# A change to a kernel

A Trainium2 kernel in raw Bass for eight cores. Each change is traced through the code before it is run; then its result is given, and at the end why.

## The inputs

From the reference program:

~~~python
D_MODEL = 1024
BATCH = 8
SEQ = 2048
DEPTH = 2
DEC_BATCH = 128
DEC_SEQ = 1
PAST_LEN = 8192
PAGE_SIZE = 128
N_A_LAYERS = DEPTH // 2
N_B_LAYERS = DEPTH - N_A_LAYERS
N_DENSE = (DEPTH + 1) // 2
N_MOE = DEPTH // 2
CONV_WIDTH = 31
CONV_CTX = CONV_WIDTH - 1
HEAD_DIM = 64
N_HEADS = D_MODEL // HEAD_DIM
N_KV_HEADS = 4
GROUP = N_HEADS // N_KV_HEADS
WINDOW = 128
BLOCK = WINDOW
D_FF = 2816
N_EXPERTS = 8
TOP_K = 2
D_EXPERT = 3584
PLE_DIM = 256
EPS = 1e-6
kernel_name = 'yoco_conformer_swa_sink_moe_decode_step'
def setup_inputs(seed: int = 0) -> dict:
    key = jax.random.key(seed)
    ks = iter(jax.random.split(key, 64))
    f32 = jnp.float32
    def nrm(shape, scale):
        return jax.random.normal(next(ks), shape, f32) * scale
    def gain(shape):
        return 1.0 + nrm(shape, 0.02)
    qd = N_HEADS * HEAD_DIM
    kvd = N_KV_HEADS * HEAD_DIM
    return {
        'x_prompt': nrm((BATCH, SEQ, D_MODEL), 1.0),
        'x_sample': nrm((DEC_BATCH, DEC_SEQ, D_MODEL), 1.0),
        'state_conv': nrm((N_A_LAYERS, DEC_BATCH, CONV_CTX, D_MODEL), 0.5),
        'cache_k': nrm((DEC_BATCH, WINDOW, N_KV_HEADS, HEAD_DIM), 1.0),
        'cache_v': nrm((DEC_BATCH, WINDOW, N_KV_HEADS, HEAD_DIM), 1.0),
        'p_prompt': nrm((DEPTH, BATCH, SEQ, PLE_DIM), 1.0),
        'p_sample': nrm((DEPTH, DEC_BATCH, DEC_SEQ, PLE_DIM), 1.0),
        'norm_mix': gain((DEPTH, D_MODEL)),
        'norm_ffn': gain((DEPTH, D_MODEL)),
        'norm_ple': gain((DEPTH, D_MODEL)),
        'conv_w_pw1': nrm((N_A_LAYERS, D_MODEL, 2 * D_MODEL), D_MODEL ** -0.5),
        'conv_b_pw1': nrm((N_A_LAYERS, 2 * D_MODEL), 0.02),
        'conv_w_dw': nrm((N_A_LAYERS, CONV_WIDTH, D_MODEL), CONV_WIDTH ** -0.5),
        'conv_b_dw': nrm((N_A_LAYERS, D_MODEL), 0.02),
        'conv_ln_g': gain((N_A_LAYERS, D_MODEL)),
        'conv_ln_b': nrm((N_A_LAYERS, D_MODEL), 0.02),
        'conv_w_pw2': nrm((N_A_LAYERS, D_MODEL, D_MODEL), D_MODEL ** -0.5),
        'conv_b_pw2': nrm((N_A_LAYERS, D_MODEL), 0.02),
        'norm_kv': gain((D_MODEL,)),
        'w_k': nrm((D_MODEL, kvd), D_MODEL ** -0.5),
        'w_v': nrm((D_MODEL, kvd), D_MODEL ** -0.5),
        'k_norm': gain((HEAD_DIM,)),
        'w_q': nrm((N_B_LAYERS, D_MODEL, qd), D_MODEL ** -0.5),
        'q_norm': gain((N_B_LAYERS, HEAD_DIM)),
        'sinks': nrm((N_B_LAYERS, N_HEADS), 0.5),
        'w_o': nrm((N_B_LAYERS, qd, D_MODEL), qd ** -0.5),
        'ffn_w_gate': nrm((N_DENSE, D_MODEL, D_FF), D_MODEL ** -0.5),
        'ffn_w_up': nrm((N_DENSE, D_MODEL, D_FF), D_MODEL ** -0.5),
        'ffn_w_down': nrm((N_DENSE, D_FF, D_MODEL), D_FF ** -0.5),
        'moe_w_router': nrm((N_MOE, D_MODEL, N_EXPERTS), D_MODEL ** -0.5),
        'moe_b_router': nrm((N_MOE, N_EXPERTS), 0.01),
        'moe_w_gate': nrm((N_MOE, N_EXPERTS, D_MODEL, D_EXPERT), D_MODEL ** -0.5),
        'moe_w_up': nrm((N_MOE, N_EXPERTS, D_MODEL, D_EXPERT), D_MODEL ** -0.5),
        'moe_w_down': nrm((N_MOE, N_EXPERTS, D_EXPERT, D_MODEL), D_EXPERT ** -0.5),
        'ple_w_gate': nrm((DEPTH, D_MODEL, D_MODEL), D_MODEL ** -0.5),
        'ple_w_proj': nrm((DEPTH, PLE_DIM, D_MODEL), PLE_DIM ** -0.5),
    }
~~~

## The kernel

This version passes the check below. Parts that the changes do not touch are left out, as marked.

~~~python
import numpy as np
import concourse.bass as bass
import concourse.mybir as mybir
from concourse.bass_utils import run_bass_kernel_spmd
F32 = mybir.dt.float32
BF16 = mybir.dt.bfloat16
I32 = mybir.dt.int32
AF = mybir.ActivationFunctionType
ALU = mybir.AluOpType
AX = mybir.AxisListType
NCORES = 8
D = 1024
SEQ = 2048
NS = 16
NT = SEQ + NS
TT = [(0, 512), (512, 512), (1024, 512), (1536, 512), (2048, NS)]
CT = [(b * 128, 128) for b in range(16)] + [(SEQ, NS)]
DFF = 2816
NFB = DFF // 256
DEX = 3584
NEXP = 8
# ... lines 22 to 29 stand in the diff
    q = np.arange(128)[None, :]
    c[:, C_ID:C_ID + 128] = np.eye(128, dtype=np.float32)
    c[:, C_ONESM:C_ONESM + 128] = 1.0 / 1024.0
    c[:, C_ONES:C_ONES + 128] = 1.0
    c[:, C_MC:C_MC + 512] = np.tile((q >= k).astype(np.float32), (1, 4))
    c[:, C_MP:C_MP + 512] = np.tile((k >= q).astype(np.float32), (1, 4))
    for a in range(4):
# ... lines 37 to 42 stand in the diff
class Res:
    __slots__ = ("w", "rs", "excl")
    def __init__(self, excl=False):
        self.w = None
        self.rs = {}
        self.excl = excl
def rl_(n):
    return [Res() for _ in range(n)]
class Sched:
# ... lines 52 to 57 left out
        self.waited = {e: {} for e in self.E}
# ... lines 59 to 69 left out
        self.waited[e][key] = val
    def deps(self, e, r, w):
        need = {}
        for res in r:
            if res.w is not None:
                k, v = res.w
                if v > need.get(k, 0):
                    need[k] = v
        for res in w:
            if res.w is not None:
                k, v = res.w
                if v > need.get(k, 0):
                    need[k] = v
            for k, v in res.rs.items():
                if v > need.get(k, 0):
                    need[k] = v
        for k, v in need.items():
            if k == "pe" and e == "pe":
                continue
            self.wait(e, k, v)
# ... lines 90 to 97 left out
    def op(self, e, fn, r=(), w=(), after=()):
        xr = [x for x in r if x.excl]
        if xr:
            r = [x for x in r if not x.excl]
            w = list(w) + xr
        self.deps(e, r, list(w) + list(after))
        inst = fn(self.E[e])
        self.cnt[e] += 1
        inst.then_inc(self.semh[e], 1)
        self.mark((e, self.cnt[e]), r, w)
    def dma(self, q, out, in_, sem, r=(), w=(), after=()):
        self._sem(sem)
        self.deps(q, r, list(w) + list(after))
        inst = self.E[q].dma_start(out=out, in_=in_)
        self.cnt[sem] += 16
        inst.then_inc(self.semh[sem], 16)
        self.mark((sem, self.cnt[sem]), r, w)
    def dmam(self, q, out, in_, sem, res, r=(), after=()):
        self._sem(sem)
        self.deps(q, r, list(after))
        inst = self.E[q].dma_start(out=out, in_=in_)
        self.cnt[sem] += 16
        inst.then_inc(self.semh[sem], 16)
        self.mark((sem, self.cnt[sem]), r, [res])
    def idma(self, out, oo, in_, io, sem, r=(), w=(), after=()):
        self._sem(sem)
        self.deps("pool", r, list(w) + list(after))
        inst = self.nc.gpsimd.indirect_dma_start(out=out, out_offset=oo, in_=in_, in_offset=io)
        self.cnt[sem] += 16
        inst.then_inc(self.semh[sem], 16)
        self.mark((sem, self.cnt[sem]), r, w)
    def barrier(self, engines=("pe", "act", "dve", "pool", "sp")):
# ... lines 130 to 134 left out
    def finish(self):
        for k in list(self.semh.keys()):
            if k != "sp":
                self.wait("sp", k, self.cnt[k])
def build():
    nc = bass.Bass("TRN2", target_bir_lowering=False)
    S = Sched(nc)
    def din(name, shape):
        return nc.dram_tensor(name, list(shape), F32, kind="ExternalInput").ap()
    def dout(name, shape):
        return nc.dram_tensor(name, list(shape), F32, kind="ExternalOutput").ap()
    x = din("x", [SEQ, D]); xs = din("xs", [NS, D]); sc = din("sc", [NS, 30, D])
# ... lines 147 to 153 stand in the diff
    ffn_gu = din("ffn_gu", [NFB, 128, 4096]); ffn_dn = din("ffn_dn", [NFB, 128, 2048])
    w_r = din("w_r", [D, 8]); b_r = din("b_r", [1, 8])
    moe_gu = din("moe_gu", [NEXP, 14, 128, 4096]); moe_dn = din("moe_dn", [NEXP, 2, 128, 28 * 512])
    plg = din("plg", [2, 128, 8 * D]); plp = din("plp", [2, 128, 2 * D])
    consts = din("consts", [128, NCONST])
    y = dout("y", [SEQ, D]); ys = dout("ys", [NS, D]); convp = dout("convp", [30, D])
    kp = dout("kp", [128, 256]); vp = dout("vp", [128, 256])
    convs = dout("convs", [NS, 30, D]); ks = dout("ks", [NS, 128, 256]); vs = dout("vs", [NS, 128, 256])
# ... lines 162 to 167 stand in the diff
    ARENA = 212800
    arena = nc.alloc_sbuf_tensor("arena", [128, ARENA // 4], F32)
    def size_of(shape, dt):
        n = 2 if dt == BF16 else 4
        for s_ in shape[1:]:
            n *= s_
        return n
    def view(off, shape, dt=F32, p0=0):
        nb_ = size_of(shape, dt)
        assert off % 4 == 0 and nb_ % 4 == 0 and off + nb_ <= ARENA, (off, nb_)
        ap = arena[p0:p0 + shape[0], off // 4:(off + nb_) // 4]
        if dt != F32:
            ap = ap.bitcast(dt)
        if len(shape) == 3:
            ap = ap.rearrange("p (a b) -> p a b", a=shape[1])
        elif len(shape) == 4:
            ap = ap.rearrange("p (a b c) -> p a b c", a=shape[1], b=shape[2])
        return ap
# ... lines 186 to 194 left out
    banks = [nc.alloc_psum_tensor("pb%d" % i, [128, 512], F32) for i in range(8)]
    b_r_ = [Res(excl=True) for _ in range(8)]
    free = list(range(8))
    def tk():
        return free.pop(0)
    def rl(*bs):
        for b in bs:
            free.append(b)
# ... lines 203 to 221 left out
    def mmgroup(bk, ncols, pairs, r, prow=128):
        def fn(e):
            last = None
            for i, (l, rr) in enumerate(pairs):
                last = e.matmul(banks[bk][0:prow, 0:ncols], l, rr, start=(i == 0), stop=(i == len(pairs) - 1))
            return last
        S.op("pe", fn, r=list(r), w=[b_r_[bk]])
    def wl(dst, src, sem, res, after=()):
        S.dma("pool", dst.rearrange("p (a f) -> p a f", f=2048), src.rearrange("p (a f) -> p a f", f=2048), sem, w=[res], after=after)
    cn = Region(206208, ARENA)
    ident, identb = cn([128, 128]), cn([128, 128], BF16)
# ... lines 233 to 240 stand in the diff
    gk, gq, gkq = cn([128, 64]), cn([128, 64]), cn([128, 64])
    epsc = cn([128, 1])
    mhalf = cn([128, 20])
    const_r, par_r, esb_r, gk_r, mh_r = rl_(5)
    B1A, B1G, BDW, LNG, LNB = 0, 8, 16, 24, 32
    def pcol(i):
        return PT[:, i:i + 1]
    HS = [view(b * 4096, [128, D]) for b in range(17)]
    H_r = rl_(17)
    xnF = view(69632, [128, 8, NT], BF16)
    xnF_r = rl_(17)
# ... lines 252 to 257 left out
    def rms_stat(i, blk, nr, src, junk, r, w, after=()):
# ... lines 259 to 263 left out
    def rms_apply(i, blk, nr, dst, src, gain, r, w, after=()):
        S.op("dve", lambda e: e.scalar_tensor_tensor(out=dst, in0=src, scalar=rsd[i][0:nr, blk:blk + 1], in1=gain[0:nr, :], op0=ALU.mult, op1=ALU.mult),
             r=r + [rsd_r[i][blk]], w=w, after=after)
    def tr8(bk, src, nr, r):
# ... lines 268 to 272 left out
        S.op("pe", fx, r=r + [const_r], w=[b_r_[bk]])
    def tr8_out(bk, nr):
        return bfb(bk)[:, :].rearrange("p (c t) -> p c t", c=8)[:, :, 0:nr]
    def gload(dst, src, sem, res, after=()):
        S.dma("sp", dst, src.to_broadcast([128, D]), sem, w=[res], after=after)
    xnT = view(164224, [128, 8, NT], BF16)
    xnT_r = rl_(17)
    sT, sT_r = xnT, [[Res() for _ in TT] for _ in range(8)]
    cb = [view(t * 16384, [128, 8, 512]) for t in range(4)] + [view(65536, [128, 8, NS])]
    cb_r = [rl_(8) for _ in TT]
# ... lines 283 to 290 stand in the diff
    W2 = view(102656, [128, 8, D], BF16)
    b2hl = view(119040, [2, D], BF16)
    b2t = view(121088, [1, D], BF16)
    gF0 = view(123136, [128, D])
    selbc = view(127232, [128, 4, 128])
    cbb = [view(131328 + i * 1024, [128, 512], BF16) for i in range(2)]
    csq = [view(133376 + i * 1024, [128, 512], BF16) for i in range(2)]
    sq = view(67584, [128, 8, NS], BF16)
    xb0 = [view(135424 + i * 2048, [128, D], BF16) for i in range(2)] + [view(114944 + i * 2048, [128, D], BF16) for i in range(2)]
    selbc_r = Res()
# ... lines 301 to 327 stand in the diff
        S.dma("sp", xst[i][0:nr, :], x[c0:c0 + nr, :] if b < 16 else xs[:, :], "xst%d" % i, w=[xst_r[i]])
    S.dma("sp", ident, consts[:, C_ID:C_ID + 128], "c0", w=[const_r])
    gload(g0, norm_mix[0:1, :], "g0", g0_r)
    for b in range(6):
        load_x(b)
# ... lines 333 to 372 stand in the diff
        S.op("pool", lambda e: e.tensor_scalar(out=gkq, in0=gkq, scalar1=0.125, scalar2=None, op0=ALU.mult), w=[gk_r])
        S.op("pool", lambda e: e.tensor_scalar(out=gq, in0=gq, scalar1=0.125, scalar2=None, op0=ALU.mult), w=[gk_r])
    def norm0(b):
        c0, nr = CT[b]
        i, j = b % 6, b % 4
        rms_stat(0, b, nr, xst[i][0:nr, :], xb0[j][0:nr, :], [xst_r[i]], [xb0_r[j]])
        yield
        rms_apply(0, b, nr, xb0[j][0:nr, :], xst[i][0:nr, :], g0, [xst_r[i], g0_r], [xb0_r[j]])
# ... lines 381 to 383 left out
        bk, = yield from get(1)
# ... lines 385 to 399 left out
    def pw1(c, t):
        s0, n = TT[t]
        W = W1[c % 3]
        bA, bG = tk(), tk()
        xr = xnT_r[4 * t:4 * t + 4] if t < 4 else [xnT_r[16]]
        mmgroup(bG, n, [(W[:, 1, kc, :], xnT[:, kc, s0:s0 + n]) for kc in range(8)], r=[W1_r[c % 3]] + xr)
        mmgroup(bA, n, [(W[:, 0, kc, :], xnT[:, kc, s0:s0 + n]) for kc in range(8)], r=[W1_r[c % 3]] + xr)
        ti = ntmp()
# ... lines 408 to 423 stand in the diff
            bk = tk()
            S.op("pe", lambda e: e.transpose(out=banks[bk][0:nr, 0:128], in_=uu[:, 0:nr], identity=ident), r=[ur, const_r], w=[b_r_[bk]])
            S.op("act", lambda e: e.copy(out=cst[t - 3][0:nr, c * 128:(c + 1) * 128], in_=banks[bk][0:nr, 0:128]), r=[b_r_[bk]], w=[cst_r[t - 3]],
                 after=xst_r if c == 0 else [])
            rl(bk)
            if c == 7:
                if t == 3:
                    S.dma("sp", convp[:, :], cst[0][0:30, :], "cst", r=[cst_r[0]])
                else:
# ... lines 433 to 455 stand in the diff
        S.op("dve", lambda e: e.tensor_scalar(out=cbb[k], in0=banks[bC][:, 0:n], scalar1=pcol(BDW + c), scalar2=None, op0=ALU.add), r=[b_r_[bC], par_r], w=[cbb_r[k]])
        S.op("act", lambda e: e.activation(out=csq[k], in_=banks[bC][:, 0:n], func=AF.Square, bias=pcol(BDW + c)), r=[b_r_[bC], par_r], w=[csq_r[k]])
        rl(bC)
    def stats(c, t):
        k = (c * 4 + t) % 2
        ps = slice(32 * t, 32 * t + 32)
# ... lines 462 to 483 stand in the diff
            tick(norm0(nx))
            nx += 1
        if t == 4:
            while live:
                tick()
# ... lines 489 to 497 stand in the diff
    wl(W2.rearrange("p k f -> p (k f)"), w2p, "w2", W2_r, after=xst_r[3:6] + xb0_r[2:4])
    S.dma("pool", b2hl[0:1, :], b_pw2[:, :], "b2", w=[b2_r])
    gload(gF0, norm_ffn[0:1, :], "gF0", gF0_r)
    b2lo_r = Res()
    for h_ in range(2):
        hs = slice(h_ * 512, h_ * 512 + 512)
        S.dma("sp", b2f, b_pw2[:, hs], "b2f", w=[b2lo_r])
        S.op("pool", lambda e: e.tensor_tensor(out=b2t[:, hs], in0=b2f, in1=b2hl[0:1, hs], op=ALU.subtract), r=[b2_r], w=[b2lo_r])
# ... lines 506 to 511 stand in the diff
        S.op("dve", lambda e: e.reciprocal(out=lnR, in_=lnR), w=[tmp_r[0]])
        S.op("dve", lambda e: e.scalar_tensor_tensor(out=lnN, in0=banks[bkM][:, :], scalar=-1.0, in1=lnR, op0=ALU.mult, op1=ALU.mult),
             r=[b_r_[bkM], tmp_r[0]], w=[tmp_r[1]])
        rl(bkM, bkQ)
    def ln_small():
        n = NS
        C, C_r = cb[4], cb_r[4]
        bM, bQ = tk(), tk()
        S.op("act", lambda e: e.copy(out=sq, in_=C), r=C_r, w=[sq_r])
        mmgroup(bM, n, [(onesm, sq[:, c, :]) for c in range(8)], r=[sq_r, par_r])
        S.op("act", lambda e: e.activation(out=sq, in_=C, func=AF.Square), r=C_r, w=[sq_r])
# ... lines 523 to 532 left out
    def ln_out(t, cs):
        s0, n = TT[t]
# ... lines 535 to 537 left out
    def ln_x(t):
        for b in range(4 * t, min(4 * t + 4, 17)):
            c0, nr = CT[b]
            S.dma("sp", HS[b][0:nr, :], x[c0:c0 + nr, :] if b < 16 else xs[:, :], "hx%d" % b, w=[H_r[b]],
                  after=cb_r[t] + ([pcs_r, usf_r, u30_r, sq_r] if b == 16 else []))
    def LN(t):
# ... lines 544 to 547 left out
        for q4 in range(4):
            cs = slice(q4 * 2, q4 * 2 + 2)
            S.op("dve", lambda e: e.tensor_tensor(out=C[:, cs], in0=C[:, cs], in1=banks[bR][:, :].unsqueeze(1).to_broadcast([128, 2, 512]), op=ALU.mult),
                 r=[b_r_[bR]], w=C_r[cs])
            S.op("dve", lambda e: e.tensor_tensor(out=C[:, cs], in0=C[:, cs], in1=banks[bN][:, :].unsqueeze(1).to_broadcast([128, 2, 512]), op=ALU.add),
                 r=[b_r_[bN]], w=C_r[cs])
            if q4 == 3:
                rl(bR, bN)
            ln_out(t, range(q4 * 2, q4 * 2 + 2))
            yield
# ... lines 558 to 564 stand in the diff
        for half in range(2):
            hs = slice(half * 512, half * 512 + 512)
            bk, = yield from get(1)
            def fn(e):
                last = None
                for kc in range(8):
                    e.matmul(banks[bk][0:nr, :], sT[:, kc, c0:c0 + nr], W2[:, kc, hs], start=(kc == 0), stop=False)
                return e.matmul(banks[bk][0:nr, :], ones_b[0:2, 0:nr], b2hl[:, hs], start=False, stop=True)
            S.op("pe", fn, r=[sT_r[c][t] for c in range(8)] + [W2_r, b2_r, par_r], w=[b_r_[bk]])
            S.op("dve", lambda e: e.tensor_tensor(out=HS[b][0:nr, hs], in0=HS[b][0:nr, hs], in1=banks[bk][0:nr, :], op=ALU.add), r=[b_r_[bk]], w=[H_r[b]])
# ... lines 575 to 581 left out
        bk, = yield from get(1)
# ... lines 583 to 594 left out
    bkM, bkQ = tk(), tk()
    for c in range(8):
        if c + 1 < 8:
            diag(c + 1)
            if c + 3 < 8:
                load_w1(c + 3)
# ... lines 601 to 606 stand in the diff
            if c == 7 and t == 2:
# ... lines 608 to 618 stand in the diff
    def load_set(n):
        i = n % 3
# ... lines 621 to 626 stand in the diff
        tick()
    ln_out(4, range(8))
    ln_x(4)
    for t in range(4):
# ... lines 631 to 639 left out
    def fgu(n, fc, t):
        s0, w = TF[t]
        W, _ = sets[n % 3]
        bA, bB = tk(), tk()
# ... lines 644 to 646 left out
        ti = ntmp()
# ... lines 648 to 651 left out
    def fdn(n, b, half):
        c0, nr = CT[b]
        _, Wd_ = sets[n % 3]
        hs = slice(half * 512, half * 512 + 512)
        bk = tk()
# ... lines 657 to 664 left out
    Wg0_r, Wp0_r, gP0_r, xz_r, yz_r, gKV_r, gM1_r, hd0 = rl_(8)
# ... lines 666 to 671 left out
    for n in range(NFB):
# ... lines 673 to 682 left out
        if n == 1:
            S.op("pool", lambda e: e.memset(xz, 0.0), w=[xz_r], after=allsT)
            for e_ in range(NEXP):
                r0 = e_ * ROWS
# ... lines 687 to 705 left out
    sg = [T3([128, 512]) for _ in range(2)]
# ... lines 707 to 723 left out
    G_OF = {b: i for i, l_ in enumerate(GRP) for b in l_}
# ... lines 725 to 747 left out
    slot = [sm([128, 17], I32) for _ in range(2)]
# ... lines 749 to 754 left out
    HD_r = rl_(17)
    scat_r = []
# ... lines 757 to 760 left out
    for en in ("act", "dve", "pool", "sp"):
# ... lines 762 to 765 left out
    def load_p(li, b, dst, res, sem):
        c0, nr = CT[b]
        S.dma("sp", dst[0:nr, :], pp[li, c0:c0 + nr, :] if b < 16 else psm[li, :, :], sem, w=[res])
    def A1(b):
        c0, nr = CT[b]
# ... lines 771 to 776 left out
        bk, = yield from get(1)
        def fp(e):
# ... lines 779 to 786 left out
        bk, = yield from get(1)
# ... lines 788 to 791 left out
        for half in range(2):
            hs = slice(half * 512, half * 512 + 512)
            bA, bB = yield from get(2)
# ... lines 795 to 802 left out
    def A2(b):
        c0, nr = CT[b]
# ... lines 805 to 811 left out
        bk, = yield from get(1)
# ... lines 813 to 816 left out
        bk, = yield from get(1)
# ... lines 818 to 857 left out
        for pr in range(2):
# ... lines 859 to 875 left out
        bk, = yield from get(1)
# ... lines 877 to 891 left out
    def B1(b):
        i3 = POS[b] % 3
        kbs = [b - 1, b] if b > 0 else [b]
        def scores(g):
            pr, gg = g // 2, g % 2
# ... lines 897 to 931 left out
        bk, = yield from get(1)
# ... lines 933 to 948 left out
    def SK():
        S.dma("pool", Kst, ck[:, :, :].rearrange("s k d -> k s d"), "kst", w=[Kst_r], after=H_r[0:6] + xnt_r[1:7] + HD_r[0:6])
        S.dma("pool", Vst, cv[:, :, :].rearrange("s k d -> k s d"), "vst", w=[Vst_r])
        for _ in range(6):
            yield
        for q4 in range(8):
            bk, = yield from get(1)
            def fx(e):
                last = None
                for k in range(4):
                    idx = q4 * 4 + k
                    s_, pr = idx // 2, idx % 2
# ... lines 961 to 967 left out
    def B1s():
        for en in ("act", "dve"):
# ... lines 970 to 972 left out
        def fs(e):
            last = None
            for s_ in range(NS):
                for g in range(4):
                    pr, gg = g // 2, g % 2
# ... lines 978 to 1003 left out
        def fo(e):
# ... lines 1005 to 1025 left out
    def B2(b):
        c0, nr = CT[b]
# ... lines 1028 to 1037 left out
        aft = [HD_r[pv_], H_r[pv_]] if b > 0 else []
# ... lines 1039 to 1042 left out
        bk, = yield from get(1)
# ... lines 1044 to 1047 left out
        bk, = yield from get(1)
# ... lines 1049 to 1056 left out
        nr = 128 if b0 < 16 else NS
# ... lines 1058 to 1062 left out
        for q_, oh in enumerate((oh1, oh2)):
# ... lines 1064 to 1086 left out
        for q_, (oh, ps) in enumerate(((oh1, pos1), (oh2, pos2))):
# ... lines 1088 to 1102 left out
    def load_gu(n, after=()):
# ... lines 1104 to 1108 left out
    def load_wd(e_, h_, q_):
        src = moe_dn[e_, h_].rearrange("p (k f) -> p k f", f=512)[:, q_ * 7:(q_ + 1) * 7, :]
# ... lines 1111 to 1143 left out
    for en in ("act", "dve", "pool", "sp"):
# ... lines 1145 to 1148 left out
    def overflow(cnti, cnt_r):
# ... lines 1150 to 1152 left out
        order = ("pe", "act", "dve", "pool", "sp")
        tab_r = Res()
        S.dma("sp", CNTD[0:1, :], cnti[0:1, :], "cntd", r=[cnt_r], w=[tab_r])
        for en in order:
# ... lines 1157 to 1167 left out
        go = {en: nc.alloc_semaphore("ov_go_" + en) for en in order if en != "sp"}
        def body(ei, row):
# ... lines 1170 to 1215 left out
            for en in order:
                if en != "sp":
                    S2.E[en].sem_inc(done, 1)
# ... lines 1219 to 1222 left out
            for en in order:
                if en != "sp":
                    nc.sync.sem_inc(go[en], 1)
            for en in order:
                if en != "sp":
                    S2.E[en].wait_ge(go[en], 1)
                    S2.E[en].sem_clear(go[en])
        top = nc.values_load(CNTD[0:1, 8:9], min_val=0, max_val=NT,
                             skip_runtime_bounds_check_because="a count of tokens lies in 0..NT")
        with nc.If(top > CAP):
            for en in order:
                for k in list(S.semh.keys()):
                    if k != en and S.cnt[k]:
                        S.E[en].wait_ge(S.semh[k], S.cnt[k])
# ... lines 1237 to 1243 left out
    bC = tk()
# ... lines 1245 to 1251 left out
    xgT_r = [Res() for _ in range(2)]
    hact = [view(122880 + i * 35840, [128, 28, 640], BF16)[:, :, 0:CAP] for i in range(2)]
    hact_r = [[Res() for _ in range(28)] for _ in range(2)]
    xst_ = [view(94208 + i * 2048, [128, D], BF16) for i in range(4)]
    xst_r_ = [Res() for _ in range(4)]
    ysta = [view(57344 + i * 2048, [128, 512]) for i in range(3)]
    ysta_r = [Res() for _ in range(3)]
    sil = [view(63488 + i * 1280, [128, 320]) for i in range(3)]
    sil_r = [Res() for _ in range(3)]
    yi, si_, xi_ = [0], [0], [0]
    ywr = []
    def load_x(e_, blk):
# ... lines 1264 to 1270 stand in the diff
        tr8(bX, xst_[i], 128, [xst_r_[i]])
        S.op("act", lambda e: e.copy(out=xgT[e_ % 2][:, :, blk * 128:(blk + 1) * 128], in_=tr8_out(bX, 128)), r=[b_r_[bX]], w=[xgT_r[e_ % 2]])
        rl(bX)
    def gu_unit(e_, b_, fc):
# ... lines 1275 to 1278 left out
        fi = b_ * 2 + fc
        for hf in range(2):
            cs = slice(hf * HALF, (hf + 1) * HALF)
            bA, bB = tk(), tk()
# ... lines 1283 to 1290 left out
    def dn_group(e_, g):
        h_, blk = g // NB, g % NB
        bk = tk()
# ... lines 1294 to 1302 left out
        r0 = e_ * ROWS + blk * 128
# ... lines 1304 to 1307 left out
    NC_ = 5
    hb = [fr_([128, D]) for _ in range(NC_)]
    pst2 = [fr_([128, 256]) for _ in range(4)]
# ... lines 1311 to 1316 left out
    hb_r, y1_r, y2_r = rl_(NC_), rl_(NC_), rl_(NC_)
    xb_r, xTb_r, pTb2_r = rl_(2), rl_(2), rl_(2)
    pst2_r, sgb_r = rl_(4), rl_(4)
    sgi = [0]
# ... lines 1321 to 1334 stand in the diff
    NG = 2 * NB
    for e_ in range(NEXP + 1):
        g = 0
        xl = []
        for b_ in range(14):
            if e_ == NEXP:
                break
            for fc in range(2):
                gu_unit(e_, b_, fc)
                u = b_ * 2 + fc + 1
# ... lines 1345 to 1372 left out
    for en in ("act", "dve", "pool", "sp"):
        S.deps(en, [], xgT_r + hact_r[0] + hact_r[1])
    def comb_a(blk):
        c0, nr = CT[blk]
        i, j = blk % NC_, blk % 2
        T = G_OF[blk]
        for q_, (yy, yr) in enumerate(((y1, y1_r), (y2, y2_r))):
# ... lines 1380 to 1382 left out
    def comb_b(blk):
        c0, nr = CT[blk]
        i, j = blk % NC_, blk % 2
        rms_apply(0, blk, nr, xb[j][0:nr, :], hb[i][0:nr, :], gpb, [hb_r[i], gpb_r], [xb_r[j]])
    def prep(blk):
        c0, nr = CT[blk]
        j = blk % 2
        bX, bP = tk(), tk()
        def fp(e):
# ... lines 1392 to 1401 left out
    def ple_mm(blk):
        c0, nr = CT[blk]
        j = blk % 2
        for half in range(2):
            hs = slice(half * 512, half * 512 + 512)
            bA, bB = tk(), tk()
# ... lines 1408 to 1424 left out
            rl(bA)
    def ple_out(blk):
        c0, nr = CT[blk]
        i = blk % NC_
        for half in range(2):
            hs = slice(half * 512, half * 512 + 512)
            bB, k = plb[half]
            S.op("dve", lambda e: e.tensor_tensor(out=sgb[k][0:nr, :], in0=sgb[k][0:nr, :], in1=banks[bB][0:nr, :], op=ALU.mult), r=[b_r_[bB]], w=[sgb_r[k]])
# ... lines 1433 to 1439 stand in the diff
    comb_a(0)
    comb_b(0)
    comb_a(1)
    prep(0)
    for blk in range(17):
# ... lines 1445 to 1456 left out
def _core_inputs(inp, c):
    f = np.ascontiguousarray
    m = {
        "x": f(inp["x_prompt"][c]), "xs": f(inp["x_sample"][c * NS:(c + 1) * NS, 0]),
        "sc": f(inp["state_conv"][0, c * NS:(c + 1) * NS]),
        "ck": f(inp["cache_k"][c * NS:(c + 1) * NS].reshape(NS, 128, 256)),
        "cv": f(inp["cache_v"][c * NS:(c + 1) * NS].reshape(NS, 128, 256)),
        "pp": f(inp["p_prompt"][:, c]), "psm": f(inp["p_sample"][:, c * NS:(c + 1) * NS, 0]),
    }
    return m
def _shared_inputs(inp):
    f = lambda a: np.ascontiguousarray(np.asarray(a, dtype=np.float32))
    def pm(w):
        w = np.asarray(w)
        return f(w.reshape(w.shape[0] // 128, 128, w.shape[1]).transpose(1, 0, 2).reshape(128, -1))
# ... lines 1472 to 1478 stand in the diff
        "ffn_gu": f(np.stack([np.asarray(inp["ffn_w_gate"][0]).reshape(8, 128, NFB, 256), np.asarray(inp["ffn_w_up"][0]).reshape(8, 128, NFB, 256)], 0)
                    .transpose(3, 2, 0, 1, 4).reshape(NFB, 128, 4096)),
        "ffn_dn": f(np.asarray(inp["ffn_w_down"][0]).reshape(NFB, 2, 128, D).transpose(0, 2, 1, 3).reshape(NFB, 128, 2048)),
        "w_r": f(inp["moe_w_router"][0]), "b_r": f(inp["moe_b_router"]).reshape(1, 8),
        "moe_gu": f(np.stack([np.asarray(inp["moe_w_gate"][0]).reshape(NEXP, 8, 128, 14, 256), np.asarray(inp["moe_w_up"][0]).reshape(NEXP, 8, 128, 14, 256)], 0)
                    .transpose(1, 4, 3, 0, 2, 5).reshape(NEXP, 14, 128, 4096)),
        "moe_dn": f(np.asarray(inp["moe_w_down"][0]).reshape(NEXP, 28, 128, 2, 512).transpose(0, 3, 2, 1, 4).reshape(NEXP, 2, 128, 28 * 512)),
        "plg": np.stack([pm(inp["ple_w_gate"][i]) for i in range(2)], 0), "plp": np.stack([pm(inp["ple_w_proj"][i]) for i in range(2)], 0),
        "consts": make_consts(),
    }
def kernel(**inputs):
    inp = {k: np.asarray(v) for k, v in inputs.items()}
# ... lines 1491 to 1508 left out
~~~

## The check

Each version is built for the chip and then run in the instruction-level simulator with its race detector on. The run must end, and the outputs must be finite and agree with the reference within bounds. A version can fail by a data race, a semaphore race, a deadlock, NaN or inf, wrong values, a read of memory that it has not written, or a refusal by the build. The simulator fills memory that was never written with NaN and refuses most reads of bytes that still belong to an earlier tile.

## Change 1, to the kernel above

~~~diff
--- before.py
+++ after.py
@@ -22,8 +22,8 @@
 EPS = 1e-6
 CAP = 640
 ROWS = 17 * 128
-C_ID, C_ONESM, C_ONES, C_MC, C_MP, C_SEL4, C_LT, C_I8, C_SB = 0, 128, 256, 384, 896, 1408, 1412, 1540, 1552
-NCONST = 1552 + 512
+C_ID, C_ONESM, C_ONES, C_MC, C_MP, C_SEL4, C_LT, C_I8, C_SB, C_ST = 0, 128, 256, 384, 896, 1408, 1412, 1540, 1552, 2064
+NCONST = 2064 + 32
 def make_consts():
     c = np.zeros((128, NCONST), np.float32)
     k = np.arange(128)[:, None]
@@ -37,6 +37,7 @@
         c[a * 30:(a + 1) * 30, C_SEL4 + a] = 1.0
     for a in range(4):
         c[a * 32, C_SB + a * 128:C_SB + (a + 1) * 128] = 1.0
+    c[:, C_ST:C_ST + 32] = (k % 32 == np.arange(32)[None, :]).astype(np.float32)
     c[:, C_LT:C_LT + 128] = (k < q).astype(np.float32)
     c[:, C_I8:C_I8 + 8] = np.arange(8, dtype=np.float32)[None, :]
     return c
@@ -147,7 +148,7 @@
     ck = din("ck", [NS, 128, 256]); cv = din("cv", [NS, 128, 256])
     pp = din("pp", [2, SEQ, 256]); psm = din("psm", [2, NS, 256])
     norm_mix = din("norm_mix", [2, D]); norm_ffn = din("norm_ffn", [2, D]); norm_ple = din("norm_ple", [2, D]); norm_kv = din("norm_kv", [1, D])
-    w1c = din("w1c", [8, 128, 2048]); vecs = din("vecs", [40, 128]); w_dw = din("w_dw", [31, D])
+    w1c = din("w1c", [8, 128, 2048]); vecs = din("vecs", [128, 48]); wds = din("wds", [128, 256]); w_dw = din("w_dw", [31, D])
     b_pw2 = din("b_pw2", [1, D]); w2p = din("w2p", [128, 8 * D])
     wkv = din("wkv", [128, 8 * 512]); k_norm = din("k_norm", [1, 64])
     wqp = din("wqp", [128, 8 * D]); q_norm = din("q_norm", [1, 64]); sinks = din("sinks", [1, 16]); wop = din("wop", [128, 8 * D])
@@ -162,6 +163,7 @@
     XG = nc.dram_tensor("xg_rows", [NEXP * ROWS, D], BF16).ap()
     YD = nc.dram_tensor("y_rows", [NEXP * ROWS, D], F32).ap()
     HD = nc.dram_tensor("h_rows", [NT, D], F32).ap()
+    UD = [nc.dram_tensor("u_rows%d" % i, [128, 32 + SEQ], BF16).ap() for i in range(2)]
     CNTD = nc.dram_tensor("cnt_row", [1, 9], I32).ap()
     HALF = CAP // 2
     NB = CAP // 128
@@ -233,8 +235,10 @@
     onesm, ones_b = cn([128, 128], BF16), cn([128, 128], BF16)
     maskc, maskp = cn([128, 512], BF16), cn([128, 512], BF16)
     sel4 = cn([128, 4])
-    PT = cn([128, 40])
-    PTw = cn([128, 31, 8])
+    PT = cn([128, 48])
+    PTs = view(200000, [128, 256])
+    id32 = view(201024, [128, 32])
+    z32 = view(201152, [128, 32], BF16)
     esb = cn([128, 16])
     esrep = cn([128, 16, 16])
     brb = cn([128, 8])
@@ -283,8 +287,12 @@
     rg = Region(69632, 102656)
     W1 = [rg([128, 2, 8, 128], BF16) for _ in range(3)]
     W1_r = rl_(3)
-    up = [rg([128, 30 + SEQ + 2], BF16) for _ in range(2)]
-    up_r = [rl_(4) for _ in range(2)]
+    SW = 540
+    St = [view(143616 + i * 4320, [128, 4, SW], BF16) for i in range(3)] + [rg([128, 4, SW], BF16)]
+    St_r = rl_(4)
+    ut = [view(156576 + i * 1024, [128, 512], BF16) for i in range(3)]
+    ut_r = rl_(3)
+    ud_r = [rl_(4) for _ in range(2)]
     xst = [rg([128, D]) for _ in range(3)] + [view(102656 + i * 4096, [128, D]) for i in range(3)]
     xst_r = rl_(6)
     cst, cst_r = xst[0:2], rl_(2)
@@ -301,27 +309,25 @@
     cbb_r, csq_r = rl_(2), rl_(2)
     W2_r, b2_r, gF0_r, sq_r = rl_(4)
     xb0_r = rl_(4)
-    Dg = [view(139520 + i * 7936, [128, 31, 128], BF16) for i in range(2)]
-    Dg_r = [rl_(2) for _ in range(2)]
+    Dg = [view(139520 + i * 2048, [128, 32, 32], BF16) for i in range(2)]
+    Dg_r = rl_(2)
     tmps = [view(156032 + i * 2048, [128, 512]) for i in range(4)]
     tmp_r = rl_(4)
-    tmpi = [0]
+    tmpi, ffn_on = [0], [False]
     def ntmp():
-        i = tmpi[0] % 4
+        i = tmpi[0] % 4 if ffn_on[0] else 2 + tmpi[0] % 2
         tmpi[0] += 1
         return i
     g0 = view(49152, [128, D])
     g0_r = Res()
-    past4, wrep = view(16384, [120, D]), view(20480, [120, D])
-    past_r, wrep_r = Res(), Res()
-    pstg = view(66048, [40, 128])
-    wst = [view(66560 + i * 512, [128, 128]) for i in range(2)]
+    wrep = view(16384, [120, D])
+    past = [view(20480 + i * 4096, [120, D]) for i in range(4)]
+    past_r, wrep_r = rl_(4), Res()
     b2f = view(129280, [1, D // 2])
     usf = [view(69248, [128, NS])]
     u30 = view(69120, [128, 30])
     pcs = view(68608, [128, 8, NS])
-    pcs_r, usf_r, u30_r, pstg_r = rl_(4)
-    wst_r = rl_(2)
+    pcs_r, usf_r, u30_r = rl_(3)
     def load_x(b):
         c0, nr = CT[b]
         i = b % 6
@@ -333,40 +339,29 @@
     S.dma("pool", identb, consts[:, C_ID:C_ID + 128], "c1", w=[const_r])
     S.op("dve", lambda e: e.memset(mhalf, -0.5), w=[mh_r])
     S.op("dve", lambda e: e.memset(epsc, EPS), w=[mh_r])
+    z_r = Res()
+    S.op("dve", lambda e: e.memset(z32, 0.0), w=[z_r])
     def load_w1(c):
         wl(W1[c % 3].rearrange("p a k f -> p (a k f)"), w1c[c], "w1_%d" % (c % 3), W1_r[c % 3])
-    for c in range(2):
-        load_w1(c)
-    S.dmam("pool", onesm, consts[:, C_ONESM:C_ONESM + 128], "c2", par_r)
-    S.dmam("pool", ones_b, consts[:, C_ONES:C_ONES + 128], "c2", par_r)
-    S.dmam("pool", maskc, consts[:, C_MC:C_MC + 512], "c2", par_r)
-    S.dmam("pool", maskp, consts[:, C_MP:C_MP + 512], "c2", par_r)
-    load_w1(2)
-    S.dma("act", selbc.rearrange("p a m -> p (a m)"), consts[:, C_SB:C_SB + 512], "selbc", w=[selbc_r])
-    S.dma("act", pstg, vecs[:, :], "pstg", w=[pstg_r])
-    for hi, (j0, j1) in enumerate(((0, 16), (16, 31))):
-        S.dma("act", wst[hi][0:(j1 - j0) * 8, :], w_dw[j0:j1, :].rearrange("j (c p) -> (j c) p", p=128), "wst%d" % hi, w=[wst_r[hi]])
-    S.dmam("act", sel4, consts[:, C_SEL4:C_SEL4 + 4], "c3", wrep_r)
-    for a in range(4):
-        S.dmam("act", wrep[a * 30:(a + 1) * 30, :], w_dw[0:30, :], "c3", wrep_r)
-    S.dma("act", past4, sc[0:4, :, :].rearrange("a j d -> (a j) d"), "past", w=[past_r])
-    S.dmam("act", esb, sinks[0:1, :].to_broadcast([128, 16]), "c4", esb_r)
-    S.dmam("act", brb, b_r[0:1, :].to_broadcast([128, 8]), "c4", esb_r)
-    S.dmam("act", gk, k_norm[0:1, :].to_broadcast([128, 64]), "c5", gk_r)
-    S.dmam("act", gq, q_norm[0:1, :].to_broadcast([128, 64]), "c5", gk_r)
+    load_w1(0)
+    S.dmam("act", PT, vecs[:, :], "c6", par_r)
+    S.dmam("act", PTs, wds[:, :], "c6", par_r)
+    S.dmam("act", id32, consts[:, C_ST:C_ST + 32], "c6", par_r)
+    for i in range(2):
+        S.dma("act", UD[i][:, 0:30], z32[:, 0:30], "uz%d" % i, r=[z_r], w=[ud_r[i][0]])
+        S.dma("act", UD[i][:, 30 + SEQ:32 + SEQ], z32[:, 0:2], "uz%d" % (2 + i), r=[z_r], w=[ud_r[i][3]])
+    def late_loads():
+        for a in range(4):
+            S.dmam("sp", wrep[a * 30:(a + 1) * 30, :], w_dw[0:30, :], "c3", wrep_r)
+        S.dmam("sp", sel4, consts[:, C_SEL4:C_SEL4 + 4], "c3", wrep_r)
+        for g4 in range(4):
+            S.dma("sp", past[g4], sc[g4 * 4:g4 * 4 + 4, :, :].rearrange("a j d -> (a j) d"), "past%d" % g4, w=[past_r[g4]])
+        S.dma("sp", selbc.rearrange("p a m -> p (a m)"), consts[:, C_SB:C_SB + 512], "selbc", w=[selbc_r])
+        S.dmam("sp", esb, sinks[0:1, :].to_broadcast([128, 16]), "c4", esb_r)
+        S.dmam("sp", brb, b_r[0:1, :].to_broadcast([128, 8]), "c4", esb_r)
+        S.dmam("sp", gk, k_norm[0:1, :].to_broadcast([128, 64]), "c5", gk_r)
+        S.dmam("sp", gq, q_norm[0:1, :].to_broadcast([128, 64]), "c5", gk_r)
     def params():
-        b = tk()
-        S.op("pe", lambda e: e.transpose(out=banks[b][:, 0:40], in_=pstg, identity=ident[0:40, 0:40]), r=[pstg_r, const_r], w=[b_r_[b]])
-        S.op("dve", lambda e: e.tensor_copy(out=PT, in_=banks[b][:, 0:40]), r=[b_r_[b]], w=[par_r])
-        rl(b)
-        for hi, (j0, j1) in enumerate(((0, 16), (16, 31))):
-            nr = (j1 - j0) * 8
-            b = tk()
-            S.op("pe", lambda e: e.transpose(out=banks[b][:, 0:nr], in_=wst[hi][0:nr, :], identity=ident[0:nr, 0:nr]), r=[wst_r[hi], const_r], w=[b_r_[b]])
-            S.op("dve", lambda e: e.tensor_copy(out=PTw[:, j0:j1, :], in_=banks[b][:, 0:nr].rearrange("p (j c) -> p j c", c=8)), r=[b_r_[b]], w=[par_r])
-            rl(b)
-        for i in range(2):
-            S.op("pool", lambda e: e.memset(up[i][:, 0:30], 0.0), w=[up_r[i][0]])
         S.op("act", lambda e: e.activation(out=esb, in_=esb, func=AF.Exp), w=[esb_r])
         S.op("pool", lambda e: e.tensor_copy(out=esrep, in_=esb.unsqueeze(1).to_broadcast([128, 16, 16])), r=[esb_r], w=[esb_r])
         S.op("pool", lambda e: e.tensor_tensor(out=gkq, in0=gk, in1=gq, op=ALU.mult), w=[gk_r])
@@ -408,16 +403,17 @@
         sg = tmps[ti]
         S.op("act", lambda e: e.activation(out=sg[:, 0:n], in_=banks[bG][:, 0:n], func=AF.Sigmoid, bias=pcol(B1G + c)), r=[b_r_[bG], par_r], w=[tmp_r[ti]])
         if t < 4:
-            u = up[c % 2]
-            S.op("dve", lambda e: e.scalar_tensor_tensor(out=u[:, 30 + s0:30 + s0 + n], in0=banks[bA][:, 0:n], scalar=pcol(B1A + c), in1=sg[:, 0:n],
-                                                         op0=ALU.add, op1=ALU.mult), r=[b_r_[bA], tmp_r[ti], par_r], w=[up_r[c % 2][t]])
+            k, pr = (c * 4 + t) % 3, c % 2
+            S.op("dve", lambda e: e.scalar_tensor_tensor(out=ut[k], in0=banks[bA][:, 0:n], scalar=pcol(B1A + c), in1=sg[:, 0:n],
+                                                         op0=ALU.add, op1=ALU.mult), r=[b_r_[bA], tmp_r[ti], par_r], w=[ut_r[k]])
+            S.dma("sp", UD[pr][:, 30 + s0:30 + s0 + n], ut[k], "ud%d%d" % (pr, t), r=[ut_r[k]], w=[ud_r[pr][t]])
         if t >= 3:
             nr = 30 if t == 3 else NS
             uu, ur = (u30, u30_r) if t == 3 else (usf[0], usf_r)
             S.op("dve", lambda e: e.scalar_tensor_tensor(out=uu[:, 0:nr], in0=banks[bA][:, n - nr:n], scalar=pcol(B1A + c), in1=sg[:, n - nr:n],
                                                          op0=ALU.add, op1=ALU.mult), r=[b_r_[bA], tmp_r[ti], par_r], w=[ur])
             if t == 4:
-                S.op("dve", lambda e: e.scalar_tensor_tensor(out=cb[4][:, c, :], in0=uu, scalar=PTw[:, 30, c:c + 1], in1=pcs[:, c, :],
+                S.op("dve", lambda e: e.scalar_tensor_tensor(out=cb[4][:, c, :], in0=uu, scalar=PT[:, 40 + c:41 + c], in1=pcs[:, c, :],
                                                              op0=ALU.mult, op1=ALU.add), r=[ur, pcs_r, par_r], w=[cb_r[4][c]])
                 S.op("dve", lambda e: e.tensor_scalar(out=cb[4][:, c, :], in0=cb[4][:, c, :], scalar1=pcol(BDW + c), scalar2=None, op0=ALU.add),
                      r=[par_r], w=[cb_r[4][c]])
@@ -433,23 +429,33 @@
                     S.dma("sp", convs[:, 29, :], cst[1][0:NS, :], "cst", r=[cst_r[1]])
         rl(bA, bG)
     def diag(c):
-        dg, dr = Dg[c % 2], Dg_r[c % 2]
-        def fdg(e):
-            last = None
-            for j in range(12):
-                last = e.activation(out=dg[:, j, :], in_=identb, func=AF.Copy, scale=PTw[:, j, c:c + 1])
-            return last
-        S.op("act", fdg, r=[const_r, par_r], w=[dr[0]])
-        S.op("dve", lambda e: e.tensor_tensor(out=dg[:, 12:31, :], in0=identb.unsqueeze(1).to_broadcast([128, 19, 128]),
-                                              in1=PTw[:, 12:31, c].unsqueeze(2).to_broadcast([128, 19, 128]), op=ALU.mult), r=[const_r, par_r], w=[dr[1]])
+        S.op("dve", lambda e: e.tensor_tensor(out=Dg[c % 2], in0=id32.unsqueeze(1).to_broadcast([128, 32, 32]),
+                                              in1=PTs[:, c * 32:(c + 1) * 32].unsqueeze(2).to_broadcast([128, 32, 32]), op=ALU.mult), r=[par_r], w=[Dg_r[c % 2]])
+    def stack(c, t):
+        s0, pr = t * 512, c % 2
+        deps = ud_r[pr][max(0, t - 1):t + 1]
+        for s_ in range(4):
+            src = UD[pr][:, s0 + s_:s0 + s_ + SW] if s0 + s_ + SW <= 32 + SEQ else UD[pr][:, s0 + s_:32 + SEQ]
+            w_ = min(SW, 32 + SEQ - s0 - s_)
+            dst = St[t][32 * s_:32 * s_ + 32, :, 0:w_]
+            if s_ == 0:
+                S.dma("sp", dst, src.rearrange("(i q) n -> q i n", q=32), "st%d" % t, r=deps, w=[St_r[t]])
+            else:
+                S.dmam("sp", dst, src.rearrange("(i q) n -> q i n", q=32), "st%d" % t, St_r[t], r=deps)
     def conv(c, t):
         s0, n = TT[t]
         bC = tk()
-        u = up[c % 2]
-        mmgroup(bC, n, [(Dg[c % 2][:, j, :], u[:, s0 + j:s0 + j + n]) for j in range(31)], r=Dg_r[c % 2] + up_r[c % 2][max(0, t - 1):t + 1])
+        def fc(e):
+            last = None
+            for m in range(8):
+                for i in range(4):
+                    last = e.matmul(banks[bC][32 * i:32 * i + 32, 0:n], Dg[c % 2][:, i * 8 + m, :], St[t][:, i, 4 * m:4 * m + n],
+                                    start=(m == 0), stop=(m == 7), tile_position=(0, 32 * i))
+            return last
+        S.op("pe", fc, r=[Dg_r[c % 2], St_r[t]], w=[b_r_[bC]])
         aft = []
         if c == 0:
-            aft = [[], [past_r, wrep_r], [], [g0_r]][t]
+            aft = [[], [past_r[0], past_r[1], past_r[2], wrep_r], [past_r[3]], [g0_r]][t]
         S.op("act", lambda e: e.activation(out=cb[t][:, c, :], in_=banks[bC][:, 0:n], func=AF.Identity, bias=pcol(BDW + c)),
              r=[b_r_[bC], par_r], w=[cb_r[t][c]], after=aft)
         k = (c * 4 + t) % 2
@@ -462,22 +468,20 @@
         S.op("pe", lambda e: e.matmul(banks[bkM][ps, :], onesm[:, 0:32], cbb[k], start=(c == 0), stop=(c == 7), tile_position=(0, 32 * t)), r=[cbb_r[k], par_r], w=[b_r_[bkM]])
         S.op("pe", lambda e: e.matmul(banks[bkQ][ps, :], onesm[:, 0:32], csq[k], start=(c == 0), stop=(c == 7), tile_position=(0, 32 * t)), r=[csq_r[k], par_r], w=[b_r_[bkQ]])
     def history(g4):
-        S.op("dve", lambda e: e.tensor_tensor(out=past4, in0=past4, in1=wrep, op=ALU.mult), r=[wrep_r], w=[past_r])
+        S.op("dve", lambda e: e.tensor_tensor(out=past[g4], in0=past[g4], in1=wrep, op=ALU.mult), r=[wrep_r], w=[past_r[g4]])
         bk = tk()
         def fh(e):
             last = None
             for c in range(8):
-                last = e.matmul(banks[bk][:, c * 4:c * 4 + 4], past4[:, c * 128:(c + 1) * 128], sel4[0:120, :], start=True, stop=True)
+                last = e.matmul(banks[bk][:, c * 4:c * 4 + 4], past[g4][:, c * 128:(c + 1) * 128], sel4[0:120, :], start=True, stop=True)
             return last
-        S.op("pe", fh, r=[past_r, wrep_r], w=[b_r_[bk]])
+        S.op("pe", fh, r=[past_r[g4], wrep_r], w=[b_r_[bk]])
         S.op("dve", lambda e: e.tensor_copy(out=pcs[:, :, g4 * 4:g4 * 4 + 4], in_=banks[bk][:, 0:32].rearrange("p (c s) -> p c s", c=8)), r=[b_r_[bk]], w=[pcs_r])
         rl(bk)
-        if g4 < 3:
-            S.dma("act", past4, sc[g4 * 4 + 4:g4 * 4 + 8, :, :].rearrange("a j d -> (a j) d"), "past", w=[past_r])
     for b in range(6):
         tick(norm0(b))
-    params()
     diag(0)
+    load_w1(1)
     nx = 6
     for t in range(5):
         while nx < 17 and nx < 4 * t + 8:
@@ -489,9 +493,19 @@
         else:
             for _ in range(2):
                 tick()
+        if t == 2:
+            late_loads()
+        if t == 4:
+            for g4 in range(4):
+                history(g4)
         pw1(0, t)
-        if t < 4:
-            history(t)
+        if 1 <= t < 4:
+            stack(0, t - 1)
+    load_w1(2)
+    S.dmam("pool", onesm, consts[:, C_ONESM:C_ONESM + 128], "c2", par_r)
+    S.dmam("pool", ones_b, consts[:, C_ONES:C_ONES + 128], "c2", par_r)
+    S.dmam("pool", maskc, consts[:, C_MC:C_MC + 512], "c2", par_r)
+    S.dmam("pool", maskp, consts[:, C_MP:C_MP + 512], "c2", par_r)
     S.dma("act", ks[:, 0:127, :], ck[:, 1:128, :], "d2d")
     S.dma("act", vs[:, 0:127, :], cv[:, 1:128, :], "d2d")
     S.dma("act", convs[:, 0:29, :], sc[:, 1:30, :], "d2d")
@@ -506,6 +520,8 @@
     S.dma("sp", b2hl[1:2, :], b2t, "b2l", r=[b2lo_r], w=[b2_r])
     lnR, lnN = tmps[0], tmps[1]
     def ln_stat():
+        for en in ("act", "dve"):
+            S.deps(en, [], St_r[2:3] + ut_r)
         S.op("act", lambda e: e.activation(out=tmps[2], in_=banks[bkM][:, :], func=AF.Square), r=[b_r_[bkM]], w=[tmp_r[2]])
         S.op("dve", lambda e: e.tensor_tensor(out=tmps[2], in0=banks[bkQ][:, :], in1=tmps[2], op=ALU.subtract), r=[b_r_[bkQ]], w=[tmp_r[2]])
         S.op("act", lambda e: e.activation(out=lnR, in_=tmps[2], func=AF.Sqrt, bias=epsc[:, 0:1]), r=[mh_r, tmp_r[2]], w=[tmp_r[0]])
@@ -558,7 +574,7 @@
         ln_x(t)
     xbF = [view(201984 + i * 2048, [128, D], BF16) for i in range(2)]
     xbF_r = rl_(2)
-    early = W1_r + up_r[0] + up_r[1] + cst_r + xst_r
+    early = W1_r + St_r[3:4] + cst_r + xst_r
     def PW2(b):
         c0, nr = CT[b]
         t = b // 4
@@ -601,6 +617,10 @@
         for t in range(4):
             if c + 1 < 8:
                 pw1(c + 1, t)
+            if t == 0:
+                stack(c, 3)
+            elif c + 1 < 8:
+                stack(c + 1, t - 1)
             conv(c, t)
             if t > 0:
                 stats(c, t - 1)
@@ -608,11 +628,13 @@
                 ln_small()
         if c + 1 < 8:
             pw1(c + 1, 4)
+        if c == 0:
+            params()
         stats(c, 3)
     ln_stat()
     sets = [[view(o, [128, 2, 8, 256], BF16), view(o + 8192, [128, 2, 1024], BF16)] for o in (143744, 131456, 119168)]
     gu_r3, dn_r3 = rl_(3), rl_(3)
-    set_old = [Dg_r[0] + Dg_r[1], [sq_r, b2lo_r, selbc_r] + xb0_r + cbb_r + csq_r + Dg_r[0], [b2_r, b2lo_r, gF0_r, selbc_r] + cbb_r]
+    set_old = [St_r[0:3] + tmp_r[0:1], [sq_r, b2lo_r, selbc_r] + xb0_r + cbb_r + csq_r + Dg_r + St_r[0:1], [b2_r, b2lo_r, gF0_r, selbc_r] + cbb_r]
     hactF = [view(102656 + i * 8256, [128, 2, NT], BF16) for i in range(2)]
     TF = [(0, 413), (413, 413), (826, 413), (1239, 413), (1652, 412)]
     hF_r = [[[Res() for _ in TF] for _ in range(2)] for _ in range(2)]
@@ -621,6 +643,7 @@
         aft = set_old[i] if n < 3 else []
         wl(sets[i][0].rearrange("p a k f -> p (a k f)"), ffn_gu[n], "fgu%d" % i, gu_r3[i], after=aft)
         wl(sets[i][1].rearrange("p a f -> p (a f)"), ffn_dn[n], "fdn%d" % i, dn_r3[i], after=aft)
+    ffn_on[0] = True
     load_set(0)
     tick(LN(0))
     while live:
@@ -1264,7 +1287,7 @@
         i = xi_[0] % 4
         xi_[0] += 1
         r0 = e_ * ROWS + blk * 128
-        S.dma("sp", xst_[i], XG[r0:r0 + 128, :], "xld%d" % i, r=scat_r + [hd0], w=[xst_r_[i]])
+        S.dma("sp", xst_[i], XG[r0:r0 + 128, :], "hd%d" % i, r=scat_r + [hd0], w=[xst_r_[i]])
         return i
     def tr_x(e_, blk, i):
         bX = tk()
@@ -1321,14 +1344,14 @@
     def fetch_h(blk):
         c0, nr = CT[blk]
         i = blk % NC_
-        S.dma("sp", hb[i][0:nr, :], HD[c0:c0 + nr, :], "fh%d" % i, r=[HD_r[blk]], w=[hb_r[i]], after=xgT_r + hact_r[0])
-        load_p(1, blk, pst2[blk % 4], pst2_r[blk % 4], "fp%d" % (blk % 4))
+        S.dma("sp", hb[i][0:nr, :], HD[c0:c0 + nr, :], "xst%d" % i, r=[HD_r[blk]], w=[hb_r[i]], after=xgT_r + hact_r[0])
+        load_p(1, blk, pst2[blk % 4], pst2_r[blk % 4], "hx%d" % (5 + blk % 4))
     def fetch_y(blk):
         c0, nr = CT[blk]
         i = blk % NC_
         T = G_OF[blk]
         for q_, (yy, yr) in enumerate(((y1, y1_r), (y2, y2_r))):
-            S.idma(yy[i][0:nr, :], None, YD[:, :], bass.IndirectOffsetOnAxis(ap=slot[q_][0:nr, blk:blk + 1], axis=0), "fy%d%d" % (q_, i),
+            S.idma(yy[i][0:nr, :], None, YD[:, :], bass.IndirectOffsetOnAxis(ap=slot[q_][0:nr, blk:blk + 1], axis=0), "scat%d" % (q_ * 5 + i),
                    r=[slot_r[q_][T], yz_r] + ywr, w=[yr[i]])
     for blk in range(NB):
         tr_x(0, blk, load_x(0, blk))
@@ -1433,7 +1456,7 @@
             rl(bB)
             S.op("dve", lambda e: e.tensor_tensor(out=hb[i][0:nr, hs], in0=hb[i][0:nr, hs], in1=sgb[k][0:nr, :], op=ALU.add), r=[sgb_r[k]], w=[hb_r[i]])
         dst = y[c0:c0 + nr, :] if blk < 16 else ys[:, :]
-        S.dma("sp", dst, hb[i][0:nr, :], "fo%d" % i, r=[hb_r[i]])
+        S.dma("sp", dst, hb[i][0:nr, :], "hx%d" % i, r=[hb_r[i]])
     for blk in range(3):
         fetch_h(blk)
         fetch_y(blk)
@@ -1472,7 +1495,10 @@
     return {
         "norm_mix": f(inp["norm_mix"]), "norm_ffn": f(inp["norm_ffn"]), "norm_ple": f(inp["norm_ple"]), "norm_kv": f(inp["norm_kv"]).reshape(1, D),
         "w1c": f(np.asarray(inp["conv_w_pw1"][0]).reshape(8, 128, 2, 8, 128).transpose(3, 1, 2, 0, 4).reshape(8, 128, 2048)),
-        "vecs": f(np.concatenate([np.asarray(inp[k][0]).reshape(-1, 128) for k in ("conv_b_pw1", "conv_b_dw", "conv_ln_g", "conv_ln_b")], 0)),
+        "vecs": f(np.concatenate([np.asarray(inp[k][0]).reshape(-1, 128) for k in ("conv_b_pw1", "conv_b_dw", "conv_ln_g", "conv_ln_b")]
+                                 + [np.asarray(inp["conv_w_dw"][0])[30].reshape(8, 128)], 0).T),
+        "wds": f(np.concatenate([np.asarray(inp["conv_w_dw"][0]), np.zeros((1, D), np.float32)], 0)
+                 .reshape(8, 4, 8, 4, 32).transpose(1, 4, 2, 3, 0).reshape(128, 256)),
         "w_dw": f(inp["conv_w_dw"][0]), "b_pw2": f(inp["conv_b_pw2"]).reshape(1, D), "w2p": pm(inp["conv_w_pw2"][0]),
         "wkv": pm(np.concatenate([np.asarray(inp["w_k"]), np.asarray(inp["w_v"])], 1)), "k_norm": f(inp["k_norm"]).reshape(1, 64),
         "wqp": pm(inp["w_q"][0]), "q_norm": f(inp["q_norm"]).reshape(1, 64), "sinks": f(inp["sinks"]).reshape(1, 16), "wop": pm(inp["w_o"][0]),
~~~

### Trace

1. The hunks in order.
- Constants: `C_ST`, a [128,32] stacked identity.
- Inputs: `vecs` [128,48], `wds` [128,256]; DRAM scratch `UD[0..1]` [128, 2080] bf16.
- `PT` grows to 48 columns; `PTs`, `id32`, `z32` at 200000..201216.
- `up` goes; `St[0..3]` (width 540), `ut[0..2]` and `ud_r` arrive.
- `Dg` becomes [128,32,32]; `ntmp` is limited to tmps 2 and 3 until `ffn_on`; `past` becomes four tiles.
- Setup loads move to act with "c6" and "uz*", or to `late_loads` on sp; `params` loses its transposes.
- `pw1` sends u to `UD`; `diag`, `stack`, `conv` and `history` change, as do loop order, `ln_stat`, `early` and `set_old`.
- Semaphore names are shared late: "hd", "xst", "hx", "scat".
- Host packing of `vecs` and `wds`.

2. SBUF placement. A `St` tile is 4*540*2 = 4320 bytes, so St[0..2] span 143616..156576 and `ut` spans 156576..159648. tmps 0 and 1 span 156032..160128 and so overlap both. Before `ffn_on`, `2 + tmpi[0] % 2` gives only tmps 2 and 3, from 160128. `ln_stat` first calls `S.deps(en, [], St_r[2:3] + ut_r)` for act and dve before touching tmps 0 and 1. `Dg` ends at 143616, exactly where St[0] begins. The body of `ln_small` is partly left out, so its use of tmps cannot be seen.

3. Region `rg`: W1 takes 12288 bytes, St[3] 4320, three xst 12288, from 69632 to 98528, below 102656. `past` spans 20480..36864: past[0..2] and wrep lie in cb[1] (16384..32768), past[3] in cb[2]. The `aft` list `[[], [past_r[0], past_r[1], past_r[2], wrep_r], [past_r[3]], [g0_r]]` names exactly these. What else lives near 200000 is in left-out lines.

4. Does `par_r` lose "c6" when the "c2" loads mark it? `dmam` replaces `res.w`, so later readers wait only for c2. The c6 bytes (`PT`, `PTs`, `id32`) are read by dve in `diag(0)` and act in `pw1(0,0)`, both before the c2 loads and both with `par_r`. Each has therefore already waited for c6 at 48. PE first names `par_r` after c2 and reads only onesm and ones_b. This closes.

5. Arithmetic of the new conv. `wds` reshapes taps as (m, s, c, i, q) and transposes to partition 32s+q, column c*32+i*8+m; tap j = 4m+s. `dst = St[t][32 * s_:32 * s_ + 32, :, 0:w_]` holds channel 32i+q at `UD` column s0+s+x. The rhs `St[t][:, i, 4 * m:4 * m + n]` therefore reads s0+4m+s+n, which is tap j. Tap 31 has weight zero. The outputs go to partitions 32i with `tile_position=(0, 32 * i)`, and the Trainium skill (PSUM) says zero regions are per bank and quadrant, so the four `start` flags do not clear one another.

6. Widths of `stack`. Largest index: m=7 gives 28+512 = 540 = SW, so every column of St is read. For t=3, s0=1536, s_=3: 1539+540 = 2079 <= 2080; the last column is 2078, the pad zeroed by the "uz" DMA. sp waited for that pad when it issued the "ud03" write with `w=[ud_r[pr][t]]`. That tile is covered.

7. The other tiles. `pw1` tile t writes `UD[pr][:, 30 + s0:30 + s0 + n]`: t=0 columns 30..541, t=1 columns 542..1053, t=2 from 1054. `stack(0,0)` with s_=3 reads columns 3..542 inclusive. Column 542 is the first column of tile 1. Its dependencies are `ud_r[pr][max(0, t - 1):t + 1]`, which for t=0 is `ud_r[0][0:1]`: tile 1 is not named. For t=1, s_=3 reads 515..1054 with `ud_r[0:2]`; column 1054 belongs to tile 2. For t=2, column 1566 belongs to tile 3. Only t=3 escapes, through the pad.

8. Is the extra column ordered some other way? The loop runs `pw1(0, 1)`, which issues "ud01" on sp, then `stack(0, 0)` on sp at once. The waits of sp before the s_=3 load are: "ud00" from `ud_r[0][0]`, and St_r[0], which is fresh. For "ud01" sp waited before issue for `ut_r[1]`, which orders the DVE write, not the DMA's completion. No line waits for "ud01" at 16 before column 542 is read.

9. Can the shared queue order them? Both DMAs start on sp. The Trainium skill (DMA) says that a DMA reading what an earlier one writes can see stale data even on the same engine and queue, and that only the full completion increment orders them. So the write of `UD[0][:, 542]` and the read by the s_=3 load are two unordered DRAM accesses.

10. Does the zero weight excuse it? It hides a stale finite value, not the access itself. On the first pass for each `UD` buffer the stale column may never have been written, and NaN times zero is NaN in the PE sum. Either way the overlap exists for c=0 and repeats: `stack(c + 1, t - 1)` follows `pw1(c + 1, t)` with the same dependency list.

11. Remaining places. In `stack`, the s_=0 load carries `w=[St_r[t]]` and waits on sp for the earlier PE reads; s_=1..3 follow on sp in issue order, after that wait, and the reader waits for the full sum of 64 on "st%d". `ut` reuse at k mod 3 waits for the "ud" DMA through `ut_r`. `history` runs after `late_loads`, with `past_r` and `wrep_r` named.

12. Late semaphore sharing: "hx0..4" for output stores and "hx5..8" for `load_p` do not meet. "hd%d" and "scat%d" join counters whose earlier waits lie in left-out lines, so they stay undecided and come later in the run anyway.

13. Weighing. The earliest fault on the printed lines is the one-column reach of `stack` into tile t+1 without a wait, met at `stack(0,0)` on every schedule, because no wait exists at all. A detector that follows DRAM should name it as a data race before any NaN or shared-counter question arises. The doubt left is whether it treats DMAs on one queue as ordered. The forecast is a data race on `UD`.

Verdict before the run: it fails with a data race (chance of passing: 17 in 100).

### Result

The version failed with a data race.

~~~text
RaceCondition: Single-core race (core 0)
READ(u_rows0) without proper synchronization with prior op WRITE(u_rows0) that updates sem_ud01 to 16, but this READ only waited on sem_ud01 >= 0. Both are SDMA packets (numbered per (queue, engine) ring, over the whole run, in the order their producers registered them): prior is packets on HWDGE queue of SP (qSPDynamicHW) engines 0,1,2,3,4,5,6,7,8,9,10,11,12,13,14,15 (#20 on engine 0); current is packets on HWDGE queue of SP (qSPDynamicHW) engines 0,1,2,3,4,5,6,7,8,9,10,11,12,13,14,15 (#24 on engine 0): the two DMAs spray these bytes over their engines differently (or the simulator does not k [cut]
Prior Instruction I-428 :  SP DMACopy out=[dt.bfloat16@u_rows0_set+542:[[2080, 128], [1, 512]]] in=[dt.bfloat16@arena_set+78800:[[106400, 128], [1, 512]]] queue=qSPDynamicHW mode=Copy oob_is_err=True cce_op=AluOpType.bypass single_packet=False ant_dge_precooked=True  update:S[sem_ud01]+=16
Current Instruction I-433 :  SP DMACopy out=[dt.bfloat16@arena_set+10286208:[[106400, 32], [540, 4], [1, 540]]] in=[dt.bfloat16@u_rows0_set+3:[[2080, 32], [66560, 4], [1, 540]]] queue=qSPDynamicHW mode=Copy oob_is_err=True cce_op=AluOpType.bypass single_packet=False ant_dge_precooked=True  update:S[sem_st0]+=16
~~~

## Trying a fix

Steps 7 to 9 found it: I-433 is the s_=3 load of stack(0,0), reading u_rows0 from column 3 for 540 columns, and I-428 writes column 542 under sem_ud01. The message is cut. The dependency slice must reach tile t+1, which also guards later rewrites.

~~~diff
--- before.py
+++ after.py
@@ -434,5 +434,5 @@
     def stack(c, t):
         s0, pr = t * 512, c % 2
-        deps = ud_r[pr][max(0, t - 1):t + 1]
+        deps = ud_r[pr][max(0, t - 1):t + 2]
         for s_ in range(4):
             src = UD[pr][:, s0 + s_:s0 + s_ + SW] if s0 + s_ + SW <= 32 + SEQ else UD[pr][:, s0 + s_:32 + SEQ]
~~~

Each stack for tiles 0 to 2 is issued after pw1 of the next tile, so the wider slice names a write already issued, and sp waits for its 16; it cannot deadlock. At t=3 the slice ends at the list's end. The read is also recorded on tile t+1, so its next rewrite waits for it. No space or semaphore is added. The remaining risk is a hidden fault: tmps in ln_small, or the shared late semaphores whose earlier uses are left out. Chance of passing: 75 in 100.

The patched version passed the check.

The pass confirms that waiting for the next tile's write removes the race; the patched version was not run on a chip. It cures the fault. It holds all four shifts of tiles 0 to 2, though only `s_ == 3` reaches the next tile. The rewrite guard is redundant: sp already waits through `St_r[t]` before the later `pw1`. The guess about hidden faults was not borne out under the check.

## Why change 1 failed

Two DMAs on one queue are not ordered as write then read; the Trainium skill on DMA asks for the full completion count. Before the change, `up` was read at most up to `s0 + 30 + n - 1`, so the same slice of `up_r` sufficed.

On a chip the raced column meets only the zero weight of tap 31. A stale finite value would change nothing; never-written scratch that happened to hold NaN or inf could spoil the sum. Neither was run.

The trace in hindsight. Steps 7 to 9 decided it, and their column arithmetic holds when recounted.

The result settles the doubt of step 13: the detector does not take these two DMAs on one queue as ordered. Step 10's NaN was not reached. Step 2 on `ln_small`, step 3 on neighbours near 200000 and step 12 on the shared names rested on left-out lines; the pass of the patched version, with those lines unchanged, shows no fault there under the check.

To carry over. When a change passes data through DRAM scratch in tiles and reads it back in shifted windows, compute the last column of the widest shift and check that the read waits, directly or through an earlier wait, for the completion of the DMA that writes it, even if a zero weight multiplies that column.
